# A change to a kernel

A Trainium2 kernel in Tile. Each change is traced through the code before it is run; then its result is given, and at the end why.

## The inputs

From the reference program:

~~~python
D_MODEL = 1024
BATCH = 1
SEQ = 512
DEPTH = 2
GRID_W = 64
CTX_LEN = 256
N_MIXERS = 4
D_FF = -(-8 * D_MODEL // (3 * 256)) * 256
DEEPNORM_ALPHA = (2 * DEPTH) ** 0.25
DEEPNORM_BETA = (8 * DEPTH) ** -0.25
LN_EPS = 1e-5
RMS_EPS = 1e-6
ROPE_BASE = 10000.0
CHUNK = 64
NEG_INF = -1e30
RET_HEADS = 4
RET_DK = D_MODEL // RET_HEADS
RET_DV = 2 * RET_DK
NA_HEADS = 16
NA_DH = D_MODEL // NA_HEADS
NA_WIN_ROWS = 8
NA_WIN_COLS = 16
NA_QBLOCK_W = 16
NA_BAND_W = NA_QBLOCK_W + NA_WIN_COLS
MLA_HEADS = 16
MLA_NOPE = 64
MLA_ROPE = 32
MLA_V = 64
MLA_Q_LORA = 512
MLA_KV_LORA = 256
MLA_QBLOCK = 128
HG_EXPAND = 128
HG_HEADS = D_MODEL // HG_EXPAND
HG_DI = D_MODEL // HG_HEADS
HG_FDIM = HG_HEADS * HG_EXPAND
DEPTH_2 = 1
HEAD_DIM = 64
SCALE = HEAD_DIM ** -0.5
NEG_INF_2 = -1e30
EPS = 1e-6
A_GROUPS = ((128, 1), (512, 4), (2048, 16))
A_HEADS_PER_GROUP = 4
A_HEADS = A_HEADS_PER_GROUP * len(A_GROUPS)
A_WIDTH = A_HEADS * HEAD_DIM
A_OUT = A_HEADS_PER_GROUP * HEAD_DIM
def setup_inputs(seed=0):
    out = dict(first_inputs(seed))
    for name, value in second_inputs(seed + 1).items():
        if name != "x":
            out[name + "_2"] = value
    return out
def setup_inputs(seed=0):
    import zlib
    import numpy as np
    out = dict(_drawn_inputs(seed))
    spreads = {}
    factors = {'ada_b': 4.115, 'na_rpb': 64.0, 'lru_ba_2': 46.386, 'lru_bx_2': 23.389}
    for name, (base, spread) in spreads.items():
        noise = np.random.default_rng([zlib.crc32(name.encode()), seed]).standard_normal(out[name].shape)
        drawn = base * np.exp(spread * noise) if base else spread * noise
        out[name] = jnp.asarray(drawn.astype(out[name].dtype))
    for name, factor in factors.items():
        out[name] = (out[name] * factor).astype(out[name].dtype)
    return out
~~~

## The kernel

This version passes the check below. Parts that the changes do not touch are left out, as marked.

~~~python
import math
from contextlib import ExitStack
import numpy as np
import concourse.bacc as bacc
import concourse.bass as bass
import concourse.tile as tile
from concourse import mybir
from concourse.bass_utils import run_bass_kernel_spmd
F32, F32R, I32 = mybir.dt.float32, mybir.dt.float32r, mybir.dt.int32
AF, ALU = mybir.ActivationFunctionType, mybir.AluOpType
AX = mybir.AxisListType.X
PSUM = bass.MemoryType.PSUM
ALPHA = float(np.float32(4 ** 0.25))
NEG = -1e30
NSLOT = 76
WB = 3
RB = 3
NF = 22
GROUP_BACK = (128, 512, 2048)
GROUP_DIL = (1, 4, 16)
class Nul:
    def __getattr__(self, n):
        return self
    def __call__(self, *a, **k):
        return self
    def __getitem__(self, k):
        return self
NUL = Nul()
class Acts:
    def __init__(self):
        self.lat, self.ctx = {}, {}
    def ap(self, k, hl, part, c0, c1):
        if part == "l":
            return self.lat[k, hl][:, c0:c1]
        o = (k % 2) * 256
        return self.ctx[k // 2, hl][:, o + c0:o + c1]
class Stream:
    def __init__(self, nc, pool, io, order):
        self.nc, self.pool, self.io, self.order = nc, pool, io, order
        self.rec = []
        self.d = self.e = self.f = self.p = 0
        self.raw, self.hl = {}, {}
    def src(self, i):
        name, j = self.order[i]
        return self.io["w_" + name][j]
    def load(self):
        t = self.pool.tile([128, 1024], F32, name="raw", tag="raw", bufs=RB)
        self.nc.sync.dma_start(t, self.src(self.d))
        self.raw[self.d] = t
        self.d += 1
    def pump(self):
        if self.order is None:
            return
        n = len(self.order)
        while self.d < n and self.d - self.e < RB:
            self.load()
        while self.e < n and self.e - self.f < WB:
            raw = self.raw.pop(self.e)
            h = self.pool.tile([128, 1024], F32R, name="wh", tag="wh", bufs=WB)
            l = self.pool.tile([128, 1024], F32R, name="wl", tag="wl", bufs=WB)
            self.nc.scalar.activation(h, raw, AF.Copy)
            self.nc.vector.tensor_tensor(l, raw, h, op=ALU.subtract)
            self.hl[self.e] = (h, l)
            self.e += 1
            if self.d < n:
                self.load()
    def get(self, name, j):
        if self.order is None:
            self.rec.append((name, j))
            return NUL, NUL
        assert self.order[self.p] == (name, j)
        if self.p not in self.hl:
            self.pump()
        self.p += 1
        return self.hl.pop(self.p - 1)
    def done(self, n=1):
        self.f += n
        self.pump()
def interleave(a, na, b, nb):
    ia = ib = 0
    da = db = False
    while not (da and db):
        if db or (not da and ia * nb <= ib * na):
            try:
                next(a)
                ia += 1
            except StopIteration:
                da = True
        else:
            try:
                next(b)
                ib += 1
            except StopIteration:
                db = True
def drain(g):
    for _ in g:
        pass
def body(nc, tc, io, sp, wp, pp, dp, order, stop=None, dbg=None):
    ws = Stream(nc, wp, io, order)
    PE, ACT, DVE, POOL = nc.tensor, nc.scalar, nc.vector, nc.gpsimd
    def S(dt=F32, name="s"):
        return sp.tile([128, 512], dt, name=name, tag="s", bufs=NSLOT)
    def big(name):
        return sp.tile([128, 1584], F32, name=name, tag="big", bufs=2)
    def bank():
        return pp.tile([128, 512], F32, name="bank", tag="bank", bufs=8)
    def small(shape, name, bufs=4, dt=F32):
        return sp.tile(shape, dt, name=name, tag="sm_" + name, bufs=bufs)
    def dump(name, ap):
        if dbg is not None and order is not None and name in dbg:
            nc.sync.dma_start(dbg[name], ap)
    hooks = []
    clock = [0]
    def after(n, fn):
        hooks.append((clock[0] + n, fn))
    def tick(n=1):
        clock[0] += n
        while True:
            due = [h for h in hooks if h[0] <= clock[0]]
            if not due:
                return
            hooks.remove(due[0])
            due[0][1]()
    def flush():
        while hooks:
            hooks.pop(0)[1]()
    background = []
    def bg(n=1):
        for _ in range(n):
            while background:
                try:
                    next(background[0])
                    break
                except StopIteration:
                    background.pop(0)
    ada_done = set()
    def bg_until(*keys):
        while not all(k in ada_done for k in keys):
            bg()
    def split_psum(src, hi, lo, scale=None):
        if scale is None:
            ACT.activation(hi, src, AF.Copy)
            DVE.tensor_tensor(lo, src, hi, op=ALU.subtract)
        else:
            ACT.activation(hi, src, AF.Copy, scale=scale)
            DVE.scalar_tensor_tensor(lo, src, scale, hi, op0=ALU.mult, op1=ALU.subtract)
    def split_sb(src, hi, lo, eng=None):
        ACT.activation(hi, src, AF.Copy)
        (eng or DVE).tensor_tensor(lo, src, hi, op=ALU.subtract)
    def rsqrt(out, v):
        g = small([128, 1], "rs_g", dt=I32)
        h = small([128, 1], "rs_h")
        t = small([128, 1], "rs_t")
        DVE.tensor_scalar(g, v.bitcast(I32), -0.5, float(0x5F3759DF), op0=ALU.mult, op1=ALU.add)
        DVE.tensor_scalar(h, v, -0.5, None, op0=ALU.mult)
        y = g.bitcast(F32)
        for it in range(3):
            DVE.tensor_tensor(t, y, y, op=ALU.mult)
            DVE.tensor_tensor(t, t, h, op=ALU.mult)
            DVE.scalar_tensor_tensor(out if it == 2 else y, t, 1.5, y, op0=ALU.add, op1=ALU.mult)
    def mm3(out, a, b, start, stop):
        PE.matmul(out, a[0], b[0], start=start, stop=False)
        PE.matmul(out, a[0], b[1], start=False, stop=False)
        PE.matmul(out, a[1], b[0], start=False, stop=stop)
    kp = sp
    ident = kp.tile([128, 128], F32, name="ident", tag="ident", bufs=1)
    nc.gpsimd.dma_start(ident, io["ident"])
    NCOL = io["cols"].shape[1] if order is not None else 1
    cols = kp.tile([128, NCOL], F32, name="cols", tag="cols", bufs=1)
    nc.gpsimd.dma_start(cols, io["cols"])
    cofs = COLS
    def col(name, j=0, n=1):
        return cols[:, cofs[name] + j:cofs[name] + j + n]
    ones = kp.tile([128, 128], F32, name="ones", tag="ones", bufs=1)
    DVE.memset(ones, 1.0)
    cond = kp.tile([128, 16], F32, name="cond", tag="cond", bufs=1)
    ACT.activation(cond, col("c", 0, 16), AF.Silu)
    mcol = [[[kp.tile([128, 8], F32, name=f"mc{l}{c}{p}", tag=f"mc{l}{c}{p}", bufs=1) for p in range(2)]
             for c in range(6)] for l in range(2)]
    gate_bc = {}
    def ada_start(chunk):
        rows = [S(name="rows") for _ in range(2)]
        for g in range(2):
            ps = bank()
            for kk in range(4):
                raw = wp.tile([128, 1024], F32, name="raw", tag="raw", bufs=RB)
                nc.sync.dma_start(raw, io["w_ada"][(chunk * 2 + g) * 4 + kk])
                for j in range(2):
                    k = 2 * kk + j
                    PE.matmul(ps[0:2, :], cond[:, 2 * k:2 * k + 2], raw[:, j * 512:j * 512 + 512],
                              start=(k == 0), stop=(k == 7))
            ACT.activation(rows[g][0:2, :], ps[0:2, :], AF.Copy)
        pc = bank()
        for k in range(8):
            PE.matmul(pc[:, 2 * k:2 * k + 2], rows[k // 4][0:2, (k % 4) * 128:(k % 4) * 128 + 128],
                      ident[0:2, 0:2], start=True, stop=True)
        for p in range(2):
            DVE.tensor_tensor(mcol[0][chunk][p], pc[:, p:16:2], col("ada_b", chunk * 8, 8), op=ALU.add)
    def ada_bg(l, chunk, parts):
        acc = {(p, g): None for p in range(parts) for g in range(2)}
        for g in range(2):
            for kk in range(4):
                for j in range(2):
                    k = 2 * kk + j
                    w = S(name="aw")
                    nc.sync.dma_start(w, io["w_ada"][((l * 6 + chunk) * 2 + g) * 4 + kk][:, j * 512:j * 512 + 512])
                    yield
                    for p in range(parts):
# ... lines 209 to 214 left out
        if chunk in (2, 5):
            for p in range(parts):
                gate_bc[l, chunk, p] = []
                for g in range(2):
                    ps = bank()
                    PE.matmul(ps, ones, acc[p, g], start=True, stop=True)
                    t = S(name="gbc")
                    src = io["ada_b"][l:l + 1, chunk * 1024 + g * 512:chunk * 1024 + g * 512 + 512]
                    nc.sync.dma_start(t, src.to_broadcast([128, 512]))
                    DVE.tensor_tensor(t, ps, t, op=ALU.add)
                    gate_bc[l, chunk, p].append(t)
                    yield
        else:
            for p in range(parts):
                pc = bank()
                for k in range(8):
                    PE.matmul(pc[:, k:k + 1], acc[p, k // 4][:, (k % 4) * 128:(k % 4) * 128 + 128],
                              ones[:, 0:1], start=True, stop=True)
                DVE.tensor_tensor(mcol[l][chunk][p], pc[:, 0:8], col("ada_b", l * 48 + chunk * 8, 8), op=ALU.add)
                yield
        ada_done.add((l, chunk))
    def out_banks(parts):
        return {p: bank() for p in parts}
    def t_mm(banks, w, act, ks, kts, cut=None, wk0=0):
        h, l = w
        for k in ks:
            wa = (h[:, (k - wk0) * 128:(k - wk0) * 128 + 128], l[:, (k - wk0) * 128:(k - wk0) * 128 + 128])
            for pi, (wi, xi) in enumerate(((0, 0), (0, 1), (1, 0))):
                for p, b in banks.items():
                    c0, c1 = (0, 256 if p == "c" else 512) if cut is None else cut
                    PE.matmul(b[:, c0:c1], wa[wi], act.ap(k, xi, p, c0, c1),
                              start=(k == kts[0] and pi == 0), stop=(k == kts[-1] and pi == 2))
    def t_gemm(name, j, act, parts, kt=8):
        w = ws.get(name, j)
        banks = out_banks(parts)
        t_mm(banks, w, act, range(kt), range(kt))
        return banks
    def t_gemm_first(keys, act, segs):
        wts = [ws.get(*k) for k in keys]
        parts = []
        for s in segs:
            if s[0] not in parts:
                parts.append(s[0])
        banks = [out_banks(parts) for _ in keys]
        for part, c0, c1, pre in segs:
            if pre is not None:
                pre()
            for b, w in zip(banks, wts):
# ... lines 263 to 265 left out
    def r_mm(out, act, k, part, t0, w, o, n, start, stop):
        mm3(out, [act.ap(k, i, part, t0, t0 + 128) for i in range(2)], [w[i][:, o:o + n] for i in range(2)],
            start, stop)
    def r_sweep(name, base, nslab, act, tiles, k0=0, tail=0, on_tile=None, banks=None, fill=None, first=0,
                pre=None, width=512):
        banks = [bank() for _ in tiles] if banks is None else banks
        kps = 1024 // width
        def part_mm(i, s, w):
            part, t0 = tiles[i]
            for kk in range(kps):
                k = kps * s + kk
                r_mm(banks[i][:, 0:width], act, k0 + k, part, t0, w, kk * width, width, k == 0, k == kps * nslab - 1)
        if first:
            wts = [ws.get(name, base + s) for s in range(first)]
            for i in range(len(tiles)):
# ... lines 281 to 304 left out
    def add_gated(R, i, half, b, gate):
        if gate is None:
            DVE.tensor_tensor(R[i][half], b, R[i][half], op=ALU.add)
        else:
            t = S(name="gt")
            DVE.tensor_tensor(t, b, gate[half], op=ALU.mult)
            POOL.tensor_tensor(R[i][half], t, R[i][half], op=ALU.add)
    stats = {}
    def ln_half(R, i, half):
        if half == 0:
            stats[i] = small([128, 2, 6], "bn", bufs=8)
        DVE.bn_stats(stats[i][:, half, :], R[i][half])
    def ln_rstd(i):
        mv = small([128, 2], "mv", bufs=8)
        DVE.bn_aggr(mv, stats[i])
        v = small([128, 1], "lnv", bufs=8)
        DVE.tensor_scalar(v, mv[:, 1:2], 1e-5, None, op0=ALU.add)
        rstd = small([128, 1], "rstd", bufs=8)
        rsqrt(rstd, v)
        return mv, rstd
    def ln_norm(R, i):
        mv, rstd = ln_rstd(i)
        for half in range(2):
            DVE.tensor_scalar(R[i][half], R[i][half], mv[:, 0:1], rstd, op0=ALU.subtract, op1=ALU.mult)
    def rms_rows(R, i, n=1024):
        ss = small([128, 2], "ss", bufs=8)
        for half in range(2):
            j = S(name="sq")
            ACT.activation(j, R[i][half], AF.Square, accum_out=ss[:, half:half + 1])
        v = small([128, 1], "rv", bufs=8)
        DVE.tensor_tensor(v, ss[:, 0:1], ss[:, 1:2], op=ALU.add)
        DVE.tensor_scalar(v, v, 1.0 / n, 1e-6, op0=ALU.mult, op1=ALU.add)
        rstd = small([128, 1], "rstd", bufs=8)
        rsqrt(rstd, v)
        return rstd
    def to_T(rows, part, c0, act, G, Bc):
        for kb in range(4):
# ... lines 342 to 360 left out
            else:
                for kk in range(2):
# ... lines 363 to 369 left out
                    POOL.tensor_tensor(lo, src, hi, op=ALU.subtract)
    def bcast_row(src, scale):
        out = []
        for half in range(2):
            t = S(name="bc")
            nc.sync.dma_start(t, src[:, half * 512:half * 512 + 512].to_broadcast([128, 512]))
            if scale is not None:
                ACT.activation(t, t, AF.Copy, scale=scale)
            out.append(t)
        return out
    def affine_rows(R, i, ga, ba):
        for half in range(2):
            POOL.tensor_tensor(R[i][half], R[i][half], ga[half], op=ALU.mult)
            POOL.tensor_tensor(R[i][half], R[i][half], ba[half], op=ALU.add)
    def coef(l, ci_sc, ci_sh, p, g=None, b=None):
        G = small([128, 8], "cG", bufs=6)
        Bc = small([128, 8], "cB", bufs=6)
        DVE.tensor_scalar(G, mcol[l][ci_sc][p], 1.0, None, op0=ALU.add)
        if g is None:
            return G, mcol[l][ci_sh][p]
        DVE.tensor_tensor(Bc, G, b, op=ALU.mult)
        DVE.tensor_tensor(Bc, Bc, mcol[l][ci_sh][p], op=ALU.add)
        DVE.tensor_tensor(G, G, g, op=ALU.mult)
        return G, Bc
# ... lines 394 to 400 left out
    U = big("U")
# ... lines 402 to 405 left out
    lg = kp.tile([128, 32], F32, name="lg", tag="lg", bufs=1)
# ... lines 407 to 431 left out
    ygd = [dp.tile([6, 128, 512], F32, name=f"ygd{h}", tag=f"ygd{h}") for h in range(3)]
    def rope(b1, b2, dst):
        t = [S(name="rp") for _ in range(4)]
        DVE.tensor_tensor(t[0], b1, cosT, op=ALU.mult)
        DVE.tensor_tensor(t[1], b2, sinT, op=ALU.mult)
        DVE.tensor_tensor(t[2], b1, sinT, op=ALU.mult)
        DVE.tensor_tensor(t[3], b2, cosT, op=ALU.mult)
        POOL.tensor_tensor(t[0], t[0], t[1], op=ALU.subtract)
        POOL.tensor_tensor(t[2], t[2], t[3], op=ALU.add)
        for j in range(2):
            for hl in range(2):
                dst.lat[j, hl] = S(F32R, "qk")
            split_sb(t[2 * j], dst.lat[j, 0], dst.lat[j, 1], POOL)
# ... lines 445 to 462 left out
    def ret_v(h):
        banks = r_sweep("ret_v", h * 4, 4, aT, TL0, fill=bg)
        V = []
        for i in range(6):
            hi, lo = S(F32R, "v"), S(F32R, "v")
            split_psum(banks[i], hi, lo)
            V.append((hi, lo))
        ws.done()
        return V
    def ret_g(h):
        banks = r_sweep("ret_g", h * 4, 4, aT, TL0, fill=bg)
        out = []
        for i in range(6):
            t = S(name="g")
            ACT.activation(t, banks[i], AF.Silu)
            out.append(t)
        ws.done()
        return out
    def ret_strip(h):
# ... lines 482 to 499 left out
        ACT.activation(st, st, AF.Copy, scale=0.0625)
        return st
    def perm(ap):
        return ap.rearrange("p (r n c) -> p n r c", r=8, n=4)
    def ret_s(q, k, st):
        A = Acts()
# ... lines 506 to 531 left out
    def ret_av(A, V, g, h, sink):
        for i, (part, t0) in enumerate(TL0):
# ... lines 534 to 549 left out
            bg()
    def yg_sink(h, done):
        stage = {}
        def sink(i, part, t0, yg):
# ... lines 554 to 571 left out
    def yg_spill(h):
        def done(stage):
            for f in range(4):
                nc.gpsimd.dma_start(ygd[h][f], stage["l"][f])
            for j in range(2):
                nc.gpsimd.dma_start(ygd[h][4 + j], stage["c"][j])
        return done
    def yg_final(h, stage):
        for f in range(4):
            ygT.lat[4 * h + f, 0], ygT.lat[4 * h + f, 1] = S(F32R, "yT"), S(F32R, "yT")
            split_sb(stage["l"][f], ygT.lat[4 * h + f, 0], ygT.lat[4 * h + f, 1], POOL if f % 2 else DVE)
        for j in range(2):
            ygT.ctx[2 * h + j, 0], ygT.ctx[2 * h + j, 1] = S(F32R, "yT"), S(F32R, "yT")
            split_sb(stage["c"][j], ygT.ctx[2 * h + j, 0], ygT.ctx[2 * h + j, 1])
    def yg_reload(h):
        stage = {"l": [S(name="ygl") for _ in range(4)], "c": [S(name="ygc") for _ in range(2)]}
        for f in range(4):
            nc.sync.dma_start(stage["l"][f], ygd[h][f])
        for j in range(2):
            nc.sync.dma_start(stage["c"][j], ygd[h][4 + j])
        yg_final(h, stage)
    for h in range(4):
        q, k = ret_qk(h)
        st = ret_strip(h)
        V = ret_v(h)
        A = ret_s(q, k, st)
# ... lines 598 to 604 left out
    R = []
    for i in range(6):
        R.append([S(name="R") for _ in range(2)])
        for half in range(2):
            nc.sync.dma_start(R[i][half], io["xr"][i][:, half * 512:half * 512 + 512])
            ACT.activation(R[i][half], R[i][half], AF.Copy, scale=ALPHA)
    def bound(sweep0, sweep1, R, tiles, gates, chain, segs_T, early=True):
        n = len(tiles)
        banks = sweep0()
# ... lines 614 to 618 left out
        def on_tile(i):
            add_gated(R, i, 1, banks1[i], gates[i])
            if early:
                ln_half(R, i, 1)
            chain(i)
            if i >= 2 and i % 2 == 0:
                segs_T(i // 2 - 1)
        banks1 = [None] * n
        sweep1(on_tile, banks1)
    def lazy_banks(store, n):
        for i in range(n):
            store[i] = bank()
        return store
    bg_until((0, 2), (0, 3), (0, 4))
    gates = [gate_bc[0, 2, 1]] * 2 + [gate_bc[0, 2, 0]] * 4
    GF = [coef(0, 4, 3, p, col("ln_g", 0, 8), col("ln_b", 0, 8)) for p in range(2)]
    uT = Acts()
    def segs0(act, GB):
        def T(pair):
            if pair == 0:
                to_T([R[0], R[1]], "c", 0, act, *GB[1])
            else:
                to_T([R[2 * pair], R[2 * pair + 1]], "l", 256 * (pair - 1), act, *GB[0])
        return T
# ... lines 643 to 649 left out
    def ffn1_evac(bg_, bu, fT, j, j0):
# ... lines 651 to 662 left out
        if "c" in bg_:
            DVE.tensor_tensor(tc_[:, 0:256], bu["c"][:, 0:256], tc_[:, 0:256], op=ALU.mult)
            split_sb(tc_[:, 0:256], fT.ap(jj, 0, "c", 0, 256), fT.ap(jj, 1, "c", 0, 256), POOL)
    def ffn1(name, act, parts, j0, j1, first=None):
        fT = Acts()
        for j in range(j0, j1):
# ... lines 669 to 682 left out
    def affine_later(R, idx, ga, ba, then=None):
        for n, i in enumerate(idx):
            def f(i=i):
                affine_rows(R, i, ga, ba)
                if then is not None:
                    then(i)
            after(2 * n + 3, f)
# ... lines 690 to 697 left out
    first = [("c", 0, 256, None), ("l", 0, 256, lambda: T0(2)), ("l", 256, 512, None)]
    for ci, (j0, j1) in enumerate(chunks):
# ... lines 700 to 707 left out
        else:
            bg_until((1, 0), (1, 1))
            GF = [coef(1, 1, 0, p, col("ln_g", 8, 8), col("ln_b", 8, 8)) for p in range(2)]
# ... lines 711 to 718 left out
    h0d = dp.tile([512, 1024], F32, name="h0d", tag="h0d")
    def h0_store(i):
        n = i - 2
        for half in range(2):
            for r in range(8):
                nc.gpsimd.dma_start(h0d[r * 64 + n * 16:r * 64 + n * 16 + 16, half * 512:half * 512 + 512],
                                    R[i][half][r * 16:r * 16 + 16])
    affine_later(R, range(2, 6), ga, ba, h0_store)
    vd = dp.tile([6, 128, 1024], F32, name="vd", tag="vd")
    msk = big("msk")
    nc.sync.dma_start(msk[:, 0:896], io["na_mask"])
    def na_v(half):
        pre = {2: lambda: T1(2)} if half == 0 else {}
        banks = r_sweep("na_v", half * 4, 4, aT, TL0, first=2 if half == 0 else 0, pre=pre, fill=bg)
        for i in range(6):
            t = S(name="vs")
            ACT.activation(t, banks[i], AF.Copy)
            nc.gpsimd.dma_start(vd[i][:, half * 512:half * 512 + 512], t)
        ws.done()
    HT = {}
    def q_stack(ps, scale, qa, qb, ql):
        for q, p0 in ((qa, 0), (qb, 64)):
            for o in (0, 64):
                ACT.activation(q[o:o + 64], ps[p0:p0 + 64], AF.Copy, scale=scale)
            DVE.scalar_tensor_tensor(ql[p0:p0 + 64], ps[p0:p0 + 64], scale, q[p0:p0 + 64], op0=ALU.mult,
                                     op1=ALU.subtract)
    def k_stack(ps, p0, kt):
        ACT.activation(kt[p0:p0 + 64], ps[p0:p0 + 64], AF.Copy)
        DVE.tensor_tensor(kt[64 - p0:128 - p0], ps[p0:p0 + 64], kt[p0:p0 + 64], op=ALU.subtract)
    def na_proj(p):
# ... lines 749 to 753 left out
        A, B = {"o": 0}, {"o": 64}
# ... lines 755 to 759 left out
        raw, rawc = S(name="vr"), S(name="vr")
# ... lines 761 to 790 left out
    def qk_mm(out, H, q0, kt, c0, c1):
        o = H["o"]
        PE.matmul(out, H["q"][:, q0:q0 + 128], kt[:, c0:c1], start=True, stop=False)
        PE.matmul(out, H["ql"][o:o + 64, q0:q0 + 128], kt[o:o + 64, c0:c1], start=False, stop=True)
    KB = ((0, 2), (0, 3), (1, 4), (2, 4))
    def na_bias(h):
        raw = S(name="br")
        nc.sync.dma_start(raw[:, 0:384], io["rpb"][h])
        bm = [S(name="bm"), S(name="bm")]
        v = [bm[0][:, 0:256], bm[1][:, 0:384], bm[1][:, 0:384], bm[0][:, 256:512]]
        POOL.tensor_tensor(v[0], raw[:, 128:384], msk[:, 0:256], op=ALU.add)
        POOL.tensor_tensor(v[1], raw[:, 0:384], msk[:, 256:640], op=ALU.add)
        POOL.tensor_tensor(v[3], raw[:, 0:256], msk[:, 640:896], op=ALU.add)
        return v
    def na_scores(h):
        H = HT[h]
# ... lines 807 to 836 left out
    def na_trans(h):
        H = HT[h]
        H["pt"] = []
        for j in range(6):
# ... lines 841 to 849 left out
            N = 128 * len(ns)
# ... lines 851 to 857 left out
    OT = {}
    def pv(b, H, n0=None):
        for j, (hi, lo, c0, N) in enumerate(H["pt"]):
            v = H["vc"][:, j] if j < 2 else H["v"][:, j - 2]
            PE.matmul(b[:, c0:c0 + N], v, hi, start=(j == 0), stop=False)
            PE.matmul(b[:, c0:c0 + N], v, lo, start=False, stop=(j == 5))
    def na_out(h):
        H = HT.pop(h)
# ... lines 866 to 872 left out
        p0 = (h % 2) * 64
# ... lines 874 to 877 left out
    od = dp.tile([8, 128, 512], F32, name="od", tag="od")
    def na_attn(p):
        for h in (2 * p, 2 * p + 1):
            if h < 16:
                na_scores(h)
                yield
            if h > 0:
                na_trans(h - 1)
                yield
                na_out(h - 1)
                yield
            if h == 16:
                return
# ... lines 891 to 901 left out
    def load_oT(p):
        for hl in range(2):
            oT.lat[p, hl] = S(F32R, "oT2")
        if p in OT:
            t = OT.pop(p)
        else:
            t = S(name="or")
            nc.sync.dma_start(t, od[p])
        split_sb(t, oT.lat[p, 0], oT.lat[p, 1])
# ... lines 911 to 915 left out
    R = []
    for i in range(4):
        R.append([S(name="R") for _ in range(2)])
# ... lines 919 to 921 left out
    GF = coef(1, 4, 3, 0, col("ln_g", 16, 8), col("ln_b", 16, 8))
    uT = Acts()
    def seg1(act, G, B, rows):
        def T(pair):
            to_T([rows[2 * pair], rows[2 * pair + 1]], "l", 256 * pair, act, G, B)
        return T
# ... lines 928 to 936 left out
    first = [("l", 0, 256, None), ("l", 256, 512, lambda: T2(1))]
# ... lines 938 to 940 left out
    X = {}
    def chain_h(i):
        mv, rstd = ln_rstd(i)
        for half in range(2):
            DVE.scalar_tensor_tensor(R[i][half], R[i][half], mv[:, 0:1], ga[half], op0=ALU.subtract, op1=ALU.mult)
            DVE.scalar_tensor_tensor(R[i][half], R[i][half], rstd, ba[half], op0=ALU.mult, op1=ALU.add)
        chain_x(i)
    def chain_x(i):
        rs = rms_rows(R, i)
        X[i] = [S(name="X") for _ in range(2)]
        for half in range(2):
            DVE.tensor_scalar(X[i][half], R[i][half], rs, None, op0=ALU.mult)
# ... lines 953 to 958 left out
    h1d = dp.tile([4, 2, 128, 512], F32, name="h1d", tag="h1d")
# ... lines 960 to 962 left out
    frd = dp.tile([20, 640], F32, name="frd", tag="frd")
    frx = dp.tile([20, 128, 640], F32, name="frx", tag="frx")
    def bias_rows():
        tab, hot = S(name="tab"), [S(name="hot") for _ in range(2)]
        nc.gpsimd.dma_start(tab[0:36, 0:20], io["rel_tab"])
        for g in range(2):
            nc.gpsimd.dma_start(hot[g][0:36, 0:320], io["rel_hot"][:, g * 320:g * 320 + 320])
        for g in range(2):
            b = bank()
            PE.matmul(b[0:20, 0:320], tab[0:36, 0:20], hot[g][0:36, 0:320], start=True, stop=True)
            t = S(name="fr")
            ACT.activation(t[0:20, 0:320], b[0:20, 0:320], AF.Copy)
            nc.gpsimd.dma_start(frd[:, g * 320:g * 320 + 320], t[0:20, 0:320])
        nc.gpsimd.dma_start(frx, frd[:, None, :].to_broadcast([20, 128, 640]))
    def strips(heads):
        t = big("strips")
        if order is not None:
            for i, h in enumerate(heads):
                f = frx[h]
                nc.gpsimd.dma_start(t[:, i * 512:i * 512 + 512],
                                    bass.AP(tensor=f.tensor, offset=f.offset + 127, ap=[[639, 128], [1, 512]]))
        return [t[:, i * 512:i * 512 + 512] for i in range(len(heads))]
    VT = {}
    def v_proj(name, base, nslab, heads, width=512, first=0, pre=None):
        banks = r_sweep(name, base, nslab, hT, TL1, first=first, pre=pre, width=width, fill=bg)
        for i in range(4):
            for g in range(width // 256):
                t = S(F32R, "vt")
                t4 = t.rearrange("p (h x c) -> p h x c", h=4, x=2)
                src = banks[i][:, g * 256:g * 256 + 256].rearrange("p (h c) -> p h c", h=4)
                ACT.activation(t4[:, :, 0, :], src, AF.Copy)
                DVE.tensor_tensor(t4[:, :, 1, :], src, t4[:, :, 0, :], op=ALU.subtract)
                for hh in range(4):
                    VT[heads[g * 4 + hh], i] = t[:, hh * 128:hh * 128 + 128]
        ws.done()
    def b2_proj(qn, kn, t, heads):
# ... lines 999 to 1003 left out
        A, B = {"o": 0}, {"o": 64}
# ... lines 1005 to 1020 left out
    class Soft:
        def __init__(self, heads, st):
            self.heads, self.st = heads, st
            n = len(heads)
            self.n = n
            self.mx, self.nm = small([128, 12], "mx2"), small([128, 4], "nm2")
            self.den = small([128, 12], "den2")
            self.rd = small([128, 4], "rd2")
            self.s = {}
            self.pt = {}
# ... lines 1031 to 1059 left out
        def trans(self, g):
            out = []
            for j in range(4):
# ... lines 1063 to 1065 left out
                N = 128 * (4 - j)
# ... lines 1067 to 1075 left out
        def pv(self, g):
            if g == 0:
                self.o = bank()
            for j, (hi, lo) in enumerate(self.pt.pop(g)):
                v = VT[self.heads[g], j]
                PE.matmul(self.o[:, j * 128:512], v, hi, start=(g == 0 and j == 0), stop=False)
                PE.matmul(self.o[:, j * 128:512], v, lo, start=False, stop=(g == self.n - 1 and j == 3))
        def out(self, dst):
            t = S(name="ot")
            ACT.activation(t[0:64], self.o[64:128], AF.Copy)
            DVE.tensor_tensor(dst, self.o[0:64], t[0:64], op=ALU.add)
    def out_pair(store, j, sf, act):
        if j % 2 == 0:
            store[j // 2] = S(name="oP")
        t = store[j // 2]
        sf.out(t[(j % 2) * 64:(j % 2) * 64 + 64])
        if j % 2 == 1:
            act.lat[j // 2, 0], act.lat[j // 2, 1] = S(F32R, "oT2"), S(F32R, "oT2")
            split_sb(t, act.lat[j // 2, 0], act.lat[j // 2, 1])
# ... lines 1095 to 1114 left out
    CST = {}
# ... lines 1116 to 1134 left out
    def chain(*gs):
        for g in gs:
            yield from g
    def gen(fn, *a, **k):
        fn(*a, **k)
        yield
    def heads_a(t):
        return [2 * t, 2 * t + 1]
    def proj_a(t):
        return b2_proj("b2_qa", "b2_ka", t, heads_a(t))
    def proj_c(t):
        return b2_proj("b2_qc", "b2_kc", t, [12 + 2 * t, 13 + 2 * t])
# ... lines 1147 to 1154 left out
    def vc_gen():
        v_proj("b2_vc", 0, 4, list(range(12, 20)))
        yield
# ... lines 1158 to 1174 left out
    LC = {}
    def lru_prep():
# ... lines 1177 to 1180 left out
        c = kp.tile([128, 48], F32, name="lruc", tag="lruc", bufs=1)
        lam = col("lam", 0, 4)
        m, e, s1, s2, pl = (c[:, 4 * i:4 * i + 4] for i in range(5))
        DVE.tensor_scalar(m, lam, -1.0, 0.0, op0=ALU.mult, op1=ALU.max)
        DVE.tensor_scalar(e, lam, -1.0, None, op0=ALU.mult)
        DVE.tensor_tensor(e, e, lam, op=ALU.min)
        ACT.activation(e, e, AF.Exp)
        DVE.tensor_scalar(s1, e, 2.0, None, op0=ALU.add)
        DVE.reciprocal(s1, s1)
# ... lines 1190 to 1201 left out
    def lru():
# ... lines 1203 to 1205 left out
        for f in range(4):
# ... lines 1207 to 1213 left out
            yield
            ba, bx = bank(), bank()
            PE.matmul(ba, LC["wa"][:, f * 128:f * 128 + 128], t, start=True, stop=True)
            PE.matmul(bx, LC["wx"][:, f * 128:f * 128 + 128], t, start=True, stop=True)
            w[f], ti[f] = S(name="lw"), S(name="li")
            ACT.activation(w[f], ba, AF.Tanh, bias=LC["ba"][:, f:f + 1], scale=0.5)
            ACT.activation(ti[f], bx, AF.Tanh, bias=LC["bx"][:, f:f + 1], scale=0.5)
            ACT.activation(w[f], w[f], AF.Tanh, bias=LC["sp2"][:, f:f + 1], scale=LC["sp2"][:, f:f + 1])
            yield
            DVE.scalar_tensor_tensor(ti[f], ti[f], 1.0, t, op0=ALU.add, op1=ALU.mult)
# ... lines 1224 to 1245 left out
        ada_done.add("lru")
    background.append(lru())
    mT = Acts()
    R = []
    for grp in range(2):
        ms = range(4 * grp, 4 * grp + 4)
        th = {}
        for m in ms:
            for x in range(3):
                b = t_gemm("b2_gt", x * 8 + m, hT, ("l",))
                th[m, x] = S(name="th")
                ACT.activation(th[m, x], b["l"], AF.Tanh, scale=0.5)
                ws.done()
                tick()
                bg(2)
        if grp == 0:
            bg_until("lru")
            for i in range(4):
                R.append([S(name="R") for _ in range(2)])
                for half in range(2):
                    nc.sync.dma_start(R[i][half], h1d[i, half])
        w = ws.get("pa", grp)
        for m in ms:
            b = bank()
            o = (m % 4) * 256
            t_mm({"l": b}, (w[0][:, o:o + 256], w[1][:, o:o + 256]), oa, range(2), range(2))
            DVE.scalar_tensor_tensor(th[m, 0], th[m, 0], 1.0, b, op0=ALU.add, op1=ALU.mult)
        ws.done()
        for m in ms:
            w = ws.get("pbc", m)
            bb, bc = bank(), bank()
            t_mm({"l": bb}, w, ob, range(4), range(4))
            DVE.scalar_tensor_tensor(th[m, 1], th[m, 1], 1.0, bb, op0=ALU.add, op1=ALU.mult)
# ... lines 1279 to 1282 left out
            mT.lat[m, 0], mT.lat[m, 1] = S(F32R, "mT"), S(F32R, "mT")
            ACT.activation(mT.lat[m, 0], th[m, 0], AF.Copy, scale=0.5)
            DVE.scalar_tensor_tensor(mT.lat[m, 1], th[m, 0], 0.5, mT.lat[m, 0], op0=ALU.mult, op1=ALU.subtract)
            ws.done()
            tick()
        dump("mg" + str(grp), th[4 * grp, 0])
# ... lines 1289 to 1292 left out
    none4 = [None] * 4
    bound(lambda: r_sweep("b2_out", 0, 4, mT, TL1),
          lambda f, st: r_sweep("b2_out", 4, 4, mT, TL1, tail=2, on_tile=f, banks=lazy_banks(st, 4)),
          R, TL1, none4, chain_x, T4, early=False)
    del mT
    first = [("l", 0, 256, None), ("l", 256, 512, lambda: T4(1))]
    dump("x2", R[0][0])
    fT = ffn1("b2_gu", uT, ("l",), 0, NF, first)
    gfin = bcast_row(io["g_final"], None)
    def finish(i):
        rs = rms_rows(R, i)
        for half in range(2):
            t = S(name="fin")
            DVE.scalar_tensor_tensor(t, R[i][half], rs, gfin[half], op0=ALU.mult, op1=ALU.mult)
            nc.sync.dma_start(io["out"][i * 128:i * 128 + 128, half * 512:half * 512 + 512], t)
    bound(lambda: r_sweep("b2_dn", 0, 11, fT, TL1),
          lambda f, st: r_sweep("b2_dn", 11, 11, fT, TL1, tail=2, on_tile=f, banks=lazy_banks(st, 4)),
          R, TL1, none4, finish, lambda p: None, early=False)
    return ws.rec
COLS = {}
def _layout(inp):
# ... lines 1314 to 1317 left out
    io = {"xT": allx.T.reshape(8, 128, 768), "xr": allx.reshape(6, 128, 1024)}
    def pack_t(w):
        K, M = w.shape
        return w.reshape(K // 128, 128, M // 128, 128).transpose(2, 1, 0, 3).reshape(M // 128, 128, K)
    def pack_r(w):
        K, N = w.shape
        return w.reshape(K // 256, 2, 128, N // 512, 512).transpose(3, 0, 2, 1, 4).reshape(-1, 128, 1024)
# ... lines 1325 to 1334 left out
    def add(name, a):
        nonlocal pos
        COLS[name] = pos
        pos += a.shape[1]
        cols.append(a)
    def cv(v):
        return v.reshape(-1, 128).T
    w = inp["na_w_qkv"]
    io["w_na_q"], io["w_na_k"], io["w_na_v"] = pack_t(w[:, :1024]), pack_t(w[:, 1024:2048]), pack_r(w[:, 2048:])
    io["w_na_out"] = pack_r(inp["na_w_out"])
    rp = np.zeros((16, 15, 64), f)
    rp[:, :, 16:47] = inp["na_rpb"]
    r, ci = np.arange(8), np.arange(16)
# ... lines 1348 to 1363 left out
    for n, a in (("lru_wa", inp["lru_wa_2"][0]), ("lru_wx", inp["lru_wx_2"][0])):
        d = np.zeros((4, 2, 64, 2, 64), f)
        for i in range(2):
            d[:, i, :, i, :] = a.reshape(4, 2, 64, 64)[:, i]
        io[n] = d.reshape(4, 128, 128).transpose(1, 0, 2).reshape(128, 512)
    sel = np.zeros((4, 20), f)
    for h in range(20):
        sel[h // 4 if h < 12 else 3, h] = 1
# ... lines 1372 to 1390 left out
    io.update(_consts())
    return {k: np.ascontiguousarray(v) for k, v in io.items()}
def _consts():
    f = np.float32
    out = {"ident": np.eye(128, dtype=f)}
    p = np.arange(128)
    u_lat = np.arange(560)[None] - 48 - ((p // 16) * 64 + p % 16)[:, None]
    u_ctx = np.arange(384)[None] - 128 - p[:, None]
    w_ctx = np.arange(640)[None] - 128 - p[:, None]
    out["utab"] = np.concatenate([u_lat, u_ctx, w_ctx], 1).astype(f)
    t = np.arange(512)
    inv = (f(10000.0) ** (-np.arange(64, dtype=f) / f(64))).astype(f)
    ang = np.concatenate([(t // 64).astype(f)[:, None] * inv, (t % 64).astype(f)[:, None] * inv], -1).astype(f)
    tp = t.reshape(8, 4, 16).transpose(1, 0, 2).ravel()
    out["rope"] = np.stack([np.cos(ang)[tp].T, np.sin(ang)[tp].T]).astype(f)
    c = np.arange(64)
    ws_ = np.clip(c - 8, 0, 48)
    ok = (c[None] >= ws_[:, None]) & (c[None] < ws_[:, None] + 16)
    m = np.where(ok, f(0), f(NEG)).astype(f)
    parts = []
    for n, k0, k1 in ((0, 0, 2), (1, 0, 3), (3, 2, 4)):
        t = m[n * 16:n * 16 + 16, k0 * 16:k1 * 16].reshape(1, 16, k1 - k0, 1, 16)
        parts.append(np.broadcast_to(t, (8, 16, k1 - k0, 8, 16)).reshape(128, -1))
    d = 511 - np.arange(640)
    dd = np.maximum(d, 0)
    big = 16 + (np.log(np.maximum(dd, 1).astype(f) / f(16)) / f(math.log(2048 / 16)) * f(16)).astype(np.int32)
    bk = np.where(dd < 16, dd, np.minimum(big, 31))
    hot = np.zeros((36, 640), f)
    hot[bk, np.arange(640)] = d >= 0
    for g in range(4):
        bad = d < 0
        if g < 3:
            bad = bad | (d > GROUP_BACK[g]) | (d % GROUP_DIL[g] != 0)
        hot[32 + g] = np.where(bad, f(NEG), f(0))
    out["rel_hot"] = hot
    out["na_mask"] = np.concatenate(parts, 1)
    return out
def build(nc, arrays, dbg=None, outs=(), **kw):
    io = {n: nc.dram_tensor(n, a.shape, mybir.dt.from_np(a.dtype), kind="ExternalInput").ap()
          for n, a in arrays.items()}
    for n, shape in outs:
        io[n] = nc.dram_tensor(n, shape, F32, kind="ExternalOutput").ap()
    order = body(NUL, NUL, NUL, NUL, NUL, NUL, NUL, None, **kw)
    with tile.TileContext(nc) as tc, ExitStack() as es:
        sp = es.enter_context(tc.tile_pool(name="sb", bufs=1))
        wp = es.enter_context(tc.tile_pool(name="wt", bufs=1))
        pp = es.enter_context(tc.tile_pool(name="ps", bufs=1, space=PSUM))
        dp = es.enter_context(tc.tile_pool(name="dr", bufs=1, space=bass.MemoryType.DRAM))
        es.enter_context(tc.manual_schedule())
        body(nc, tc, io, sp, wp, pp, dp, order, dbg={n: io[n] for n, _ in outs}, **kw)
def kernel(**inputs):
    arrays = _layout({n: np.asarray(a) for n, a in inputs.items()})
    nc = bacc.Bacc("TRN2", target_bir_lowering=False, num_devices=1)
    build(nc, arrays, outs=[("out", (512, 1024))])
    r = run_bass_kernel_spmd(nc, [arrays], core_ids=[0])
    return r.results[0]["out"].reshape(1, 512, 1024)
~~~

## The check

Each version is built for the chip and then run in the instruction-level simulator with its race detector on. The run must end, and the outputs must be finite and agree with the reference within bounds. A version can fail by a data race, a semaphore race, a deadlock, NaN or inf, wrong values, a read of memory that it has not written, or a refusal by the build. The simulator fills memory that was never written with NaN and refuses most reads of bytes that still belong to an earlier tile. Tile gives a tile its slot at its first write; tiles of one tag take their slots in the order in which the code first writes them, while other ready work may be reordered; a deadlock over slots is found when the kernel is built.

## Change 1, to the kernel above

~~~diff
--- before.py
+++ after.py
@@ -8,16 +8,281 @@
 from concourse.bass_utils import run_bass_kernel_spmd
 F32, F32R, I32 = mybir.dt.float32, mybir.dt.float32r, mybir.dt.int32
 AF, ALU = mybir.ActivationFunctionType, mybir.AluOpType
+NOSYNC = mybir.DependencyInfo(mybir.DependencyClass.NoSync, mybir.DependencyReason.DATA)
 AX = mybir.AxisListType.X
 PSUM = bass.MemoryType.PSUM
 ALPHA = float(np.float32(4 ** 0.25))
 NEG = -1e30
+DEBUG = True
 NSLOT = 76
 WB = 3
 RB = 3
 NF = 22
 GROUP_BACK = (128, 512, 2048)
 GROUP_DIL = (1, 4, 16)
+class Eng:
+    def __init__(self, rec, name, obj):
+        self.rec, self.name, self.obj = rec, name, obj
+    def __getattr__(self, meth):
+        fn = getattr(self.obj, meth)
+        def call(*a, **k):
+            self.rec.add(self.name, meth, fn, a, k)
+        return call
+class Pools:
+    def __init__(self, rec, pool):
+        self.rec, self.pool = rec, pool
+    def tile(self, shape, dtype, name, tag, bufs=1):
+        t = self.pool.tile(shape, dtype, name=name, tag=tag, bufs=bufs)
+        self.rec.tiles[t.tensor.name] = (tag, bufs)
+        return t
+class Recorder:
+    WINDOW = 2500
+    SETS = {"Silu": ("silu",), "Exp": ("exp",), "Tanh": ("exp", "silu", "gelu"), "Sqrt": ("sqrt",),
+            "Gelu_apprx_tanh": ("gelu",)}
+    def __init__(self, nc):
+        self.nc = nc
+        self.ops, self.tiles, self.hist = [], {}, {}
+        self.bias = 0
+        self.fin = {}
+        for n in ("tensor", "vector", "scalar", "gpsimd", "sync"):
+            setattr(self, n, Eng(self, n, getattr(nc, n)))
+    @staticmethod
+    def region(ap):
+        dims = ap.ap
+        ext = sum((c - 1) * abs(s) for s, c in dims[1:]) + 1
+        if ap.space == bass.MemoryType.DRAM:
+            s, c = dims[0]
+            return (0, 1, ap.offset, ap.offset + (c - 1) * abs(s) + ext)
+        pitch, n = dims[0]
+        p0, f0 = divmod(ap.offset, pitch)
+        if ap.space == PSUM:
+            return (0, 128, 0, 512)
+        return (p0, p0 + n, f0, f0 + ext)
+    def add(self, eng, meth, fn, a, k):
+        i = len(self.ops)
+        outs = [a[0]] + [v for n, v in k.items() if n == "accum_out"]
+        ins = [v for v in a[1:] if isinstance(v, bass.AP)]
+        ins += [v for n, v in k.items() if n != "accum_out" and isinstance(v, bass.AP)]
+        preds, names = set(), []
+        for w, aps in ((False, ins), (True, outs)):
+            for ap in aps:
+                n = ap.tensor.name
+                if n not in self.tiles:
+                    continue
+                r = self.region(ap)
+                names.append(n)
+                h = self.hist.setdefault(n, [])
+                keep = []
+                for e in h:
+                    j, we, q = e
+                    hit = (w or we) and q[0] < r[1] and r[0] < q[1] and q[2] < r[3] and r[2] < q[3]
+                    if hit and j != i:
+                        preds.add(j)
+                    if not (w and hit and r[0] <= q[0] and q[1] <= r[1] and r[2] <= q[2] and q[3] <= r[3]):
+                        keep.append(e)
+                keep.append((i, w, r))
+                self.hist[n] = keep
+        self.ops.append((eng, meth, fn, a, k, preds, list(dict.fromkeys(names)), i + self.bias))
+    def cost(self, op):
+        eng, meth, _, a, k = op[:5]
+        out = a[0]
+        n = 1
+        for _, c in out.ap[1:]:
+            n *= c
+        ps = any(isinstance(v, bass.AP) and v.space == PSUM for v in a)
+        if meth == "dma_start":
+            b = 4 * n * out.ap[0][1]
+            return (60.0 if eng == "sync" else 1040.0), b / 360.0
+        if eng == "tensor":
+            m = a[2] if meth == "matmul" else a[1]
+            f = 4 if meth == "matmul" and m.dtype == F32 else 1
+            return max(n, 256) * f / 2.4 + 1, 0
+        if eng == "scalar":
+            src = a[1]
+            n = 1
+            for _, c in src.ap[1:]:
+                n *= c
+            ptr = sum(isinstance(k.get(x), bass.AP) for x in ("bias", "scale"))
+            return n / 1.2 + (145 if ps else 94) + 93 * ptr, 0
+        if eng == "gpsimd":
+            return n * 2.3 + 70, 0
+        if meth in ("reduce_max", "tensor_reduce", "bn_stats"):
+            n = 1
+            for _, c in a[1].ap[1:]:
+                n *= c
+        fast = meth in ("tensor_scalar", "tensor_copy", "memset") and not ps
+        return n / (1.92 if fast else 0.96) + 69, 0
+    def issue(self, tc):
+        import heapq
+        ops = self.ops
+        N = len(ops)
+        nsucc = [[] for _ in range(N)]
+        npred = [0] * N
+        for i, op in enumerate(ops):
+            npred[i] = len(op[5])
+            for j in op[5]:
+                nsucc[j].append(i)
+        first, last, left = {}, {}, {}
+        allocs = [[] for _ in range(N)]
+        for i, op in enumerate(ops):
+            for n in op[6]:
+                if n not in first:
+                    first[n] = i
+                    allocs[i].append(n)
+                last[n] = i
+                left[n] = left.get(n, 0) + 1
+        self.total = dict(left)
+        cap = {}
+        level = {}
+        for n, (tag, bufs) in self.tiles.items():
+            if n in first:
+                cap[tag] = bufs
+                level.setdefault(tag, np.zeros(N + 1, np.int32))
+        for n in first:
+            t = self.tiles[n][0]
+            level[t][first[n]] += 1
+            level[t][last[n] + 1] -= 1
+        for t in level:
+            level[t] = np.cumsum(level[t])
+        used = {t: 0 for t in cap}
+        waiting = {t: [] for t in cap}
+        done = [False] * N
+        ready_t = [0.0] * N
+        engs = ("tensor", "vector", "scalar", "gpsimd", "sync")
+        ready = {e: [] for e in engs}
+        free = {e: 0.0 for e in engs}
+        dma_free = 0.0
+        front = 0
+        beyond = []
+        events = []
+        seq = 0
+        aset = None
+        start = [0.0] * N
+        def push(t, kind, x):
+            nonlocal seq
+            heapq.heappush(events, (t, seq, kind, x))
+            seq += 1
+        def arrive(i):
+            if i >= front + self.WINDOW:
+                heapq.heappush(beyond, i)
+            else:
+                heapq.heappush(ready[ops[i][0]], (ops[i][7], i))
+        for i in range(N):
+            if npred[i] == 0:
+                push(0.0, "r", i)
+        now = 0.0
+        nd = 0
+        while nd < N:
+            progressed = True
+            while events and events[0][0] <= now:
+                t, _, kind, x = heapq.heappop(events)
+                if kind == "r":
+                    arrive(x)
+                elif kind == "f":
+                    tag = self.tiles[x][0]
+                    used[tag] -= 1
+                    for i in waiting[tag]:
+                        arrive(i)
+                    waiting[tag] = []
+            while progressed:
+                progressed = False
+                for e in engs:
+                    if free[e] > now or not ready[e]:
+                        continue
+                    held = None
+                    while ready[e]:
+                        pr, i = heapq.heappop(ready[e])
+                        ok = True
+                        for n in allocs[i]:
+                            t = self.tiles[n][0]
+                            need = sum(self.tiles[m][0] == t for m in allocs[i])
+                            if used[t] + need > cap[t] or (
+                                    i > front and level[t][front:i].max() + need > cap[t]):
+                                ok = False
+                                waiting[t].append(i)
+                                break
+                        if ok:
+                            held = i
+                            break
+                    if held is None:
+                        continue
+                    i = held
+                    op = ops[i]
+                    for n in allocs[i]:
+                        t = self.tiles[n][0]
+                        used[t] += 1
+                        level[t][front:i] += 1
+                    hold, xfer = self.cost(op)
+                    if e == "scalar" and op[1] == "activation":
+                        s = self.SETS.get(op[3][2].name)
+                        if s is not None and aset not in s:
+                            aset = s[0]
+                            hold += 1283
+                    start[i] = now
+                    end = now + hold
+                    free[e] = end
+                    if op[1] == "dma_start":
+                        b = max(now + (1100 if e == "sync" else 1700), dma_free)
+                        dma_free = b + xfer
+                        fin = dma_free + (900 if e == "sync" else 1500)
+                    else:
+                        fin = end
+                    push(end, "w", e)
+                    done[i] = True
+                    nd += 1
+                    for j in nsucc[i]:
+                        npred[j] -= 1
+                        ready_t[j] = max(ready_t[j], fin + (60 if ops[j][0] != e else 0))
+                        if npred[j] == 0:
+                            push(max(ready_t[j], now), "r", j)
+                    for n in op[6]:
+                        left[n] -= 1
+                        self.fin[n] = max(self.fin.get(n, 0.0), fin)
+                        if left[n] == 0:
+                            push(self.fin[n] + 60, "f", n)
+                    moved = False
+                    while front < N and done[front]:
+                        front += 1
+                        moved = True
+                    if moved:
+                        while beyond and beyond[0] < front + self.WINDOW:
+                            j = heapq.heappop(beyond)
+                            heapq.heappush(ready[ops[j][0]], (ops[j][7], j))
+                        for t in waiting:
+                            if waiting[t]:
+                                for j in waiting[t]:
+                                    heapq.heappush(ready[ops[j][0]], (ops[j][7], j))
+                                waiting[t] = []
+                    progressed = True
+            if nd < N:
+                now = events[0][0]
+        self.estimate = max(free.values())
+        if DEBUG:
+            od = sorted(range(N), key=lambda i: (start[i], i))
+            live = {t: 0 for t in cap}
+            peak = dict(live)
+            cnt = {}
+            for i in od:
+                for n in allocs[i]:
+                    t = self.tiles[n][0]
+                    live[t] += 1
+                    peak[t] = max(peak[t], live[t])
+                for n in ops[i][6]:
+                    cnt[n] = cnt.get(n, 0) + 1
+                    if cnt[n] == sum(1 for o in () ) + self.total[n]:
+                        live[self.tiles[n][0]] -= 1
+            print({t: (peak[t], cap[t]) for t in peak if peak[t] > cap[t] or t in ('s', 'bank')}, live['s'], self.estimate)
+        newest = {}
+        for i in range(N):
+            _, _, fn, a, k = ops[i][:5]
+            ins = fn(*a, **k).ins
+            before = set()
+            for q in [ins.engine] + [self.tiles[n][0] for n in allocs[i]]:
+                if q in newest:
+                    before.add(newest[q])
+                newest[q] = ins.name
+            for b in before:
+                tc.add_manual_dep(ins, b, NOSYNC, reason="issue order")
 class Nul:
     def __getattr__(self, n):
         return self
@@ -1436,8 +1701,10 @@
         wp = es.enter_context(tc.tile_pool(name="wt", bufs=1))
         pp = es.enter_context(tc.tile_pool(name="ps", bufs=1, space=PSUM))
         dp = es.enter_context(tc.tile_pool(name="dr", bufs=1, space=bass.MemoryType.DRAM))
-        es.enter_context(tc.manual_schedule())
-        body(nc, tc, io, sp, wp, pp, dp, order, dbg={n: io[n] for n, _ in outs}, **kw)
+        rec = Recorder(nc)
+        body(rec, tc, io, *(Pools(rec, p) for p in (sp, wp, pp, dp)), order, dbg={n: io[n] for n, _ in outs}, **kw)
+        rec.issue(tc)
+        return rec
 def kernel(**inputs):
     arrays = _layout({n: np.asarray(a) for n, a in inputs.items()})
     nc = bacc.Bacc("TRN2", target_bir_lowering=False, num_devices=1)
~~~

### Trace

1. Hunks in order.
 - Globals: `NOSYNC` (a dependency record) and `DEBUG = True`.
 - `Eng`, `Pools`: wrappers that record each engine call and note each tile's tag and `bufs`.
 - `Recorder.add`, `region`, `cost`: keep a per-tile access history, predecessors and an estimated duration.
 - `Recorder.issue`: simulates an issue order with `used`, `level`, `front`, prints a summary, then emits every call.
 - `build`: drops `tc.manual_schedule()`; runs `body` with the recorder and wrapped pools, then `rec.issue(tc)`.
 No shape, index, tag size, PSUM bank or explicit semaphore of `body` is altered.

2. In what order are instructions emitted? `od` is sorted by the simulated `start`, but it is read only under `if DEBUG:`. Emission is `for i in range(N): _, _, fn, a, k = ops[i][:5]` and `ins = fn(*a, **k).ins`. `i` is the record index, so op 0 is the first recorded call (the `ident` load on gpsimd), op 1 the `cols` load, and the last is the last output store. Tile therefore traces the same calls in the same program order as before, so read-after-write, write-after-read and write-after-write tracking sees the same accesses.

3. With manual scheduling gone, may Tile reorder? The edges are built from `[ins.engine] + [self.tiles[n][0] for n in allocs[i]]`. Op 0: `newest` is empty, so no edge. Op 1 on the same queue, tag `cols`: an edge to op 0. A middle trip, `ACT.activation(h, raw, AF.Copy)` writing a new `wh`: edges to the preceding scalar instruction and to the preceding first writer of tag `wh`. The last store: an edge to the preceding sync instruction. Each engine is thus one chain, and each tag's first writers another, all pointing backward in program order. The documented call takes the later instruction and the earlier one's name, which `tc.add_manual_dep(ins, b, NOSYNC, ...)` matches.

4. Can an instruction get an edge to itself? That needs two newly allocated tiles of one tag in a single instruction, since the second pass would find `newest[q] == ins.name`. The printed candidates have two outputs: `ACT.activation(j, R[i][half], AF.Square, accum_out=ss[:, half:half + 1])`. There `j` is tag `s` and `ss` is tag `sm_ss`. Matmuls allocate one bank; other printed ops have one output and already written inputs. No self-edge in the printed lines.

5. Do the chains deadlock against slots? Take the smallest unscheduled index: every engine and tag edge points to a smaller index, as does every data edge. Its slot is free once all earlier releases have happened, provided the program-order live count fits `bufs`. The base version ran these calls in order with the same 76 `s` slots, 8 banks and smaller tags. A later allocator cannot steal a slot, because its tag edge puts it after. No cycle is formed.

6. Can the Python simulation run dry at `now = events[0][0]`? Consider `front = p`. All predecessors of `p` are done, so its ready event exists or has arrived. If it is parked in `waiting`, the test is only `used[t] + need > cap[t]`, because `i > front` is false. Earlier tiles whose uses are over have an `"f"` event pending. An early op was admitted only with `level[t][front:i].max() + need <= cap[t]`, and then added itself with `level[t][front:i] += 1`; so at `p` live tiles plus the need of `p` stay within `cap`. The `"f"` event re-arrives waiters. When `front` moves, every waiter is pushed back and `ready` is refilled from `beyond` up to `front + 2500`. Thus the front op always has an event to come, and the loop ends with `nd == N`.

7. Index arithmetic: `level` has N + 1 entries, so `last[n] + 1 = N` is legal. `level[t][front:i].max()` is guarded by `i > front`, so the slice is never empty. `self.total = dict(left)` is copied before the decrements, so the debug count reaches its target. `sum(1 for o in () )` is 0. Nothing raises here.

8. Do the wrappers accept the calls? `Pools.tile(self, shape, dtype, name, tag, bufs=1)` matches `S`, `big`, `bank`, `small`, `kp.tile` and the DRAM calls without `bufs` (`ygd`, `vd`, `od` and others), whose pool has `bufs=1`. `body` reads `nc.tensor/vector/scalar/gpsimd/sync`, and all five are set. `call` returns None; no printed line uses a returned instruction. `(eng or DVE)` works, since `Eng` defines no `__bool__` on the type. The first `body` pass still uses `NUL`.

9. Are operands frozen correctly? Access patterns are built at the recorded call and stored; all `pool.tile()` calls now precede all instructions. Since a slot is given at the first write, that shift does not bind any slot early. `y = g.bitcast(F32)` and the hand-built `bass.AP(tensor=f.tensor, ...)` reach the builder unchanged. If a bitcast were missed in `self.hist`, only the unused estimate would change, since real dependencies are drawn by Tile.

10. `region` and `cost`: SBUF uses `pitch, n = dims[0]`; printed SBUF views have a nonzero partition step, and zero-stride broadcasts are DRAM sources, handled before the `divmod`. `op[3][2].name` needs a positional function, which every printed `activation` supplies. `a[2]` is the moving operand of every printed `matmul`.

11. PSUM: is an accumulation group broken? The Trainium skill's PSUM page says a `first_mm` matmul clears bits over the whole bank and quadrants, so interleaving matters. The tensor engine's chain keeps the exact matmul order of the base, so clears fall where they did. Evacuations are ordered by Tile's bank tracking.

12. Could `NOSYNC` weaken a true dependency between the same pair, for instance two consecutive DVE ops where the Trainium skill's VectorE page says a same-engine read-after-write needs a semaphore? The manual edge is an added record; traced accesses still produce their own dependency. No printed line replaces one, but how both merge is inside the builder.

13. Not decidable from print: the omitted parts of `_layout`, `a_attn`, `ada_bg`, `b2_proj`, `bound`, `c_attn`, `ffn1`, `ffn1_evac`, `lru`, `lru_prep`, `na_*`, `r_sweep`, `ret_*`, `scores`, `sink`, `soft`, `t_gemm_first`, `to_T`, `trans`, `xg_gen`, `yg_sink` could hold a keyword output or function.

14. Weighing: the change records, estimates, and replays in program order. The riskiest new access is slot reuse without the manual schedule; it is closed by `for q in [ins.engine] + [self.tiles[n][0] for n in allocs[i]]` over `range(N)`. The residue is an argument form in an unseen line, which would make the build refuse. The forecast is a pass.

Verdict before the run: it passes the check (chance of passing: 80 in 100).

### Result

The version passed the check.

## Why change 1 passed

A near version deadlocked:

~~~text
DeadlockException: Deadlock detected!
Tile kt_1972 (needed by I-13892, InstActivation from kernel.py::261) is waiting for a slot of tag 's' of pool 'sb' (bufs=76); all of that tag's slots are held by acc_1940, act_1807, act_1808, act_1811, act_1812, act_1815, act_1816, act_1819, act_1820, act_1837, act_1838, act_1839, act_1840, act_1843, act_1844, act_1845, act_1846, act_1849, act_1850, act_1851, act_1852, act_1855, act_1856, act_1857, act_1858, aw_2710, aw_2712, aw_2713, aw_2714, aw_2715, aw_2716, aw_2717, bm_1979, bm_1980, bm_1997, bm_1998, bm_2052, bm_2053, bm_2088, bm_2143, bm_2179, bm_2234, bm_2270, bm_2325, bm_2361, bm_2416, [cut]
[cut]
~~~

From that version to this one:

~~~diff
--- before.py
+++ after.py
@@ -14,4 +14,5 @@
 ALPHA = float(np.float32(4 ** 0.25))
 NEG = -1e30
+DEBUG = True
 NSLOT = 76
 WB = 3
@@ -131,4 +132,5 @@
                 last[n] = i
                 left[n] = left.get(n, 0) + 1
+        self.total = dict(left)
         cap = {}
         level = {}
@@ -256,6 +258,21 @@
                 now = events[0][0]
         self.estimate = max(free.values())
+        if DEBUG:
+            od = sorted(range(N), key=lambda i: (start[i], i))
+            live = {t: 0 for t in cap}
+            peak = dict(live)
+            cnt = {}
+            for i in od:
+                for n in allocs[i]:
+                    t = self.tiles[n][0]
+                    live[t] += 1
+                    peak[t] = max(peak[t], live[t])
+                for n in ops[i][6]:
+                    cnt[n] = cnt.get(n, 0) + 1
+                    if cnt[n] == sum(1 for o in () ) + self.total[n]:
+                        live[self.tiles[n][0]] -= 1
+            print({t: (peak[t], cap[t]) for t in peak if peak[t] > cap[t] or t in ('s', 'bank')}, live['s'], self.estimate)
         newest = {}
-        for i in sorted(range(N), key=lambda i: (start[i], i)):
+        for i in range(N):
             _, _, fn, a, k = ops[i][:5]
             ins = fn(*a, **k).ins
~~~

The weak point is slots. Without `tc.manual_schedule()`, Tile schedules, so what it holds to is the order in which calls are replayed and the edges in `for q in [ins.engine] + [self.tiles[n][0] for n in allocs[i]]`. Each engine, and each tag's first writers, becomes one chain in replay order.

The line that keeps this right is `for i in range(N):`. Every edge points back to a smaller record index, so the base kernel's allocation order, which fits 76 `s` slots, is kept. The simulated `start` times reach only `od` and the print.

In the near version, that loop read `for i in sorted(range(N), key=lambda i: (start[i], i)):`. Its message has `kt_1972`, written by an InstActivation, waiting while all 76 slots of `s` are held, among them `bm_2416` and `aw_2717`. If the numbers follow creation, as is likely, tiles made later took slots ahead of `kt_1972`; index order then most likely puts its first write before theirs.

`DEBUG` and `self.total` only feed a print. Why the estimator's order fails in Tile, although `used` stays within `cap` in its own model, is not printed. The deciding rule comes from the code (edges follow replay order) and the message (a deadlock over slots). The near version failed at build, so no program reached a chip.

The trace in hindsight. The forecast was right. Step 2 decided it, by finding that `od` serves only the print and that emission runs over `range(N)`; steps 3 and 5 turned that into backward edges and slot order. 

The pass settles, for the build and simulator, step 12's doubt about how a NoSync edge combines with a traced dependency, and step 13's doubt about unseen call forms. Step 13 names functions with left-out lines, but not `body` itself, whose own lines are also left out in places. Steps 4, 8 and 10 speak for printed lines only, and step 5 takes the slot fit from the base version's pass.

The trace did not ask what replaying by `start` would have done, which is the failure the near version shows. Behaviour on a chip: not run.

To carry over. When a recorder replays a Tile kernel, check which order the emitting loop really follows and that its engine and first-writer edges keep an allocation order known to fit each tag's `bufs`. An estimator that counts slots within capacity does not show that Tile can schedule its order.
